# Hybrid-attention transformer trunk with gated feed-forward blocks in split precision

A Trainium2 kernel in Tile, and a series of changes to it. Each change is traced through the code, then its result is given.

The kernel runs a two-layer trunk over 512 tokens of width 1024, with attention mixing and feed-forward blocks of 22 hidden tiles of 128 rows each. Every fp32 operand of a large product is split into a high and a low part, and `mm3`, `mm3y` and `product` issue the three matmuls of `PASS` per product into PSUM. In `ffn` the first `n_std` hidden tiles use plain gate and up products of `xn.hl`; the later ones use `gate_up`, a Strassen-type scheme that reads the quarter tiles `Quarters.build` prepared during the standard steps. The gated tiles are kept in `hs`, or in `late` and then split into `hs`, and the down projection sums all 22 for each of eight output tiles. Tiles are taken by tag from pools with fixed slot counts (`qk` 8, `b` 16, `pt` 4), and tracked reads and writes order the engines and release the slots.

## The inputs

The reference program's inputs, by name, type and shape:

~~~text
x: float32 [1, 512, 1024]
positions: int32 [1, 512]
ffn1_norm: float32 [2, 1024]
ffn1_wg: float32 [2, 1024, 2816]
ffn1_wu: float32 [2, 1024, 2816]
ffn1_wd: float32 [2, 2816, 1024]
mix_norm: float32 [2, 1024]
w_in: float32 [2, 1024, 2290]
mla_q_norm: float32 [2, 192]
mla_kv_norm: float32 [2, 128]
mla_w_uq: float32 [2, 192, 576]
mla_w_ukv: float32 [2, 128, 768]
nsa_pe_k: float32 [2, 32, 64]
nsa_pe_v: float32 [2, 32, 64]
nsa_phi_k1: float32 [2, 2048, 64]
nsa_phi_k2: float32 [2, 64, 64]
nsa_phi_v1: float32 [2, 2048, 64]
nsa_phi_v2: float32 [2, 64, 64]
diff_lq1: float32 [2, 32]
diff_lk1: float32 [2, 32]
diff_lq2: float32 [2, 32]
diff_lk2: float32 [2, 32]
diff_sub_norm: float32 [2, 64]
w_out: float32 [2, 1024, 1024]
ffn2_norm: float32 [2, 1024]
ffn2_wg: float32 [2, 1024, 2816]
ffn2_wu: float32 [2, 1024, 2816]
ffn2_wd: float32 [2, 2816, 1024]
final_norm: float32 [1024]
~~~

## The kernel

This version passes the check below. Parts that the changes do not touch are left out, as marked.

~~~python
import math
from itertools import islice
from contextlib import ExitStack
import concourse.bass as bass
import concourse.tile as tile
from concourse import mybir
from concourse._compat import with_exitstack
F32 = mybir.dt.float32
F32R = mybir.dt.float32r
BF16 = mybir.dt.bfloat16
I32 = mybir.dt.int32
AF = mybir.ActivationFunctionType
ALU = mybir.AluOpType
AX = mybir.AxisListType
P = 128
T = 512
NT = T // P
D = 1024
KD = D // P
DFF = 2816
KF = DFF // P
L = 2
EPS = 1e-6
NB = 16
WPAD = 2 * (T + 32)
A_SCALE = 96.0 ** -0.5
B_SCALE = 64.0 ** -0.5
C_SCALE = 32.0 ** -0.5
INV_A = [float.fromhex(v) for v in (
    "0x1.0000000000000p+0", "0x1.c2ef780000000p-2", "0x1.8d27600000000p-3", "0x1.5dc95a0000000p-4",
    "0x1.3411900000000p-5", "0x1.0f53860000000p-6", "0x1.ddee9e0000000p-8", "0x1.a4ee400000000p-9",
    "0x1.72ba420000000p-10", "0x1.46831a0000000p-11", "0x1.1f91f00000000p-12", "0x1.fa8b860000000p-14",
    "0x1.be21880000000p-15", "0x1.88ec200000000p-16", "0x1.5a0f4e0000000p-17", "0x1.30c94e0000000p-18")]
INV_B = [float.fromhex(v) for v in (
    "0x1.0000000000000p+0", "0x1.8d27600000000p-3", "0x1.3411900000000p-5", "0x1.ddee9e0000000p-8",
    "0x1.72ba420000000p-10", "0x1.1f91f00000000p-12", "0x1.be21880000000p-15", "0x1.5a0f4e0000000p-17")]
INV_C = [float.fromhex(v) for v in (
    "0x1.0000000000000p+0", "0x1.3411900000000p-5", "0x1.72ba420000000p-10", "0x1.be21880000000p-15")]
T_POS = [(0, 0), (1, 0), (2, 0), (1, 384)]
C_ID, C_ONE, C_BLK, C_MSK, C_CM, C_C01, C_FRQ, C_SGN, C_END = 0, 128, 256, 384, 512, 640, 768, 771, 774
PLAN = [
    ("c0", "", "f.f..fb.f..f.b.bf..bb...", "p2 p0 cl1 cl2"),
    ("c1", "c0", "f.f..b..ff.f..fbb..bb...", "lat p1 b8 cl3 an"),
    ("c2", "c1", "ff....fbf..f.bb..f.bb...", "t9 ak0 av0"),
    ("c3", "c2", "ff...f.bf.f..bbf..bb...", "b4 aq0 cn0 aq1 b5 b3"),
    ("a0", "c3", "f.bf..b.b.fb...b.", "av1"),
    ("a1", "a0", "f..bbf...bf..b.b..", "aq2 ak1 cn1 phk aq3"),
    ("a2", "a1", "f.b.fb...fb.b..b", "b6"),
    ("a3", "a2", "f...bf.b.f.b.b..b.", "fk aq4 ak2 aq5 phv bq0 bq1 b7 bq2 fv bk00"),
    ("a4", "a3", "f.fb..bfb.b.b..", "v24 v24 kv bk10"),
    ("a5", "a4", "f.bf..bb.fb....b..", "v16 pc v32 vx out"),
    ("b00", "a5", "f..bf...bf.b...b.b.", "o8 pt"),
    ("b01", "b00", "f..bf..bf.b..b..b.", "o8"),
    ("b10", "b01", "f..bf...bf.b...b.b.", "o8"),
    ("b11", "b10", "f..bf...bf.b...b.b.", "o8"),
    ("b20", "b11", "f..bf...bf.b...b.b.", "o8"),
    ("b21", "b20", "f..bf...bf.b...b.b.", "bk01 bk11 o8"),
    ("b30", "b21", "f..bf...bf.b...b.b.", "o8"),
    ("b31", "b30", "f.bf....bfb....b.b.", "o10"),
    ("b40", "b31", "f..bf...bf...bb..b.", "o6"),
    ("b41", "b40", "f..bf...bfb....b.b.", "o8"),
    ("b50", "b41", "f.bfb...fb...b.b.", "o4"),
    ("b51", "b50", "f..fb...bf.b...b.b.", "o12"),
    ("", "b51", "f.bf..b.fb..b.b.", "o8"),
]
SPARE = ('an', 'h6', 'h9', 'ho3', 'ho4', 'hq0', 'hq1', 'hq2', 'hq3', 'w0', 'w2', 'w3', 'w7')
NROW = 2
NSTD = 6
RAWS, WHLS = 4, 4
HALF = T // 2
@with_exitstack
def tile_hybrid_trunk(ctx: ExitStack, tc: tile.TileContext, I, out, dbg=None):
    nc = tc.nc
    pe, ve, sc, gp, sy = nc.tensor, nc.vector, nc.scalar, nc.gpsimd, nc.sync
    cp = ctx.enter_context(tc.tile_pool(name="cp", bufs=1))
    wp = ctx.enter_context(tc.tile_pool(name="wp", bufs=1))
    bp = ctx.enter_context(tc.tile_pool(name="bp", bufs=1))
    tp = ctx.enter_context(tc.tile_pool(name="tp", bufs=1))
    sp = ctx.enter_context(tc.tile_pool(name="sp", bufs=1))
    pp = ctx.enter_context(tc.tile_pool(name="pp", bufs=1, space=bass.MemoryType.PSUM))
    dp = ctx.enter_context(tc.tile_pool(name="dp", bufs=1, space=bass.MemoryType.DRAM))
    uid = [0]
    def nm(s):
        uid[0] += 1
        return f"{s}_{uid[0]}"
    BANKS = {"m": 3, "s": 2, "t": 2, "o": 1}
    ALL = "mstmstmo"
    turn = [0]
    def psum(tags, shape=(P, T)):
        turn[0] += 1
        tag = tags[turn[0] % len(tags)]
        return pp.tile(list(shape), F32, tag=tag, name=nm("ps" + tag), bufs=BANKS[tag])
    def btile(dt=F32R, shape=(P, 2, T)):
        return bp.tile(list(shape), dt, tag="b", name=nm("b"), bufs=NB)
    PAIRS = {"qk": 8, "pt": 4}
    def pair(tag, dt=F32R):
        return bp.tile([P, 2, T], dt, tag=tag, name=nm(tag), bufs=PAIRS[tag])
    def tmp(dt=F32, shape=(P, T)):
        return tp.tile(list(shape), dt, tag="t", name=nm("t"), bufs=6)
    def wide():
        return tp.tile([P, 1280], F32, tag="pn", name=nm("pn"), bufs=4)
    def two():
        w = wide()
        return w[:, 0:T], w[:, T:2 * T]
    def loaded(src):
        t = tp.tile([P, T], F32, tag="xin", name=nm("xin"), bufs=2)
        sy.dma_start(t, src)
        return t
    def small(shape, tag, dt=F32, bufs=2):
        return sp.tile(list(shape), dt, tag=tag, name=nm(tag), bufs=bufs)
    def f32(ap):
        return ap.bitcast(F32) if ap.dtype == F32R else ap
    def split(src, hi, lo, scale=None, eng=ve):
        high = sc.copy(hi, src) if scale is None else sc.mul(hi, src, scale)
        if scale is None:
            eng.tensor_tensor(lo, src, f32(hi), op=ALU.subtract)
        else:
            eng.scalar_tensor_tensor(lo, src, scale, f32(hi), op0=ALU.mult, op1=ALU.subtract)
        return high
    def weight_tiles():
        return (wp.tile([P, 8 * P], F32, tag="raw", name=nm("raw"), bufs=RAWS),
                wp.tile([P, 2, WPAD], F32R, tag="whl", name=nm("whl"), bufs=WHLS))
    def weights(src, rows=P, cols=8 * P, eng=gp):
        raw, hl = weight_tiles()
        sy.dma_start(raw[:rows, :cols], src)
        split(raw[:rows, :cols], hl[:rows, 0, :cols], hl[:rows, 1, :cols], eng=eng)
        return hl
    def move(dst, src):
        return sy.dma_start(f32(dst), f32(src))
    PASS = ((0, 0), (0, 1), (1, 0))
    def mm3(ps, pairs, first=True, last=True):
        n = len(pairs)
        for k, (w, x) in enumerate(pairs):
            for j, (a, b) in enumerate(PASS):
                pe.matmul(ps, w(a), x(b), start=first and k == 0 and j == 0, stop=last and k == n - 1 and j == 2)
    def rsqrt_slow(ps, mul, r):
        ms, y = tmp(), tmp()
        sc.activation(y, ps, AF.Ln, bias=epst, scale=mul)
        sc.activation(ms, ps, AF.Identity, bias=epst, scale=mul)
        sc.activation(y, y, AF.Exp, scale=-0.5)
        gp.tensor_tensor(r, y, y, op=ALU.mult)
        gp.tensor_tensor(r, r, ms, op=ALU.mult)
        sc.activation(r, r, AF.Identity, bias=halft, scale=-0.5)
        gp.tensor_tensor(r, r, y, op=ALU.mult)
        return r
    def rsqrt(ps, mul, r):
        n = ps.shape[1]
        ms, y = tmp()[:, :n], tmp()[:, :n]
        sc.activation(y, ps, AF.Ln, bias=epst, scale=mul)
        ve.tensor_scalar(ms, ps, mul, EPS, op0=ALU.mult, op1=ALU.add)
        sc.activation(y, y, AF.Exp, scale=-0.5)
        ve.scalar_tensor_tensor(r, y, -0.5, y, op0=ALU.mult, op1=ALU.mult)
        ve.tensor_tensor(r, r, ms, op=ALU.mult)
        ve.scalar_tensor_tensor(r, r, 1.5, y, op0=ALU.add, op1=ALU.mult)
        return r
    sc.preload_act_table_set("natural_log_exp_and_others")
    gains = cp.tile([P, 3 * L + 1, KD], F32, name="gains")
    sy.dma_start(gains, I["gains"])
    x0 = [t[:, j] for t in [btile(F32) for _ in range(KD // 2)] for j in range(2)]
    w0 = [weight_tiles() for _ in range(2)]
    H = 4 * P
# ... lines 162 to 167 left out
    zero = cp.tile([P, T], BF16, name="zero")
# ... lines 169 to 172 left out
    cst = cp.tile([P, C_END], F32, name="cst")
# ... lines 174 to 179 left out
    idb = cp.tile([P, P], BF16, name="idb")
    mskb = cp.tile([P, 2 * P], BF16, name="mskb")
# ... lines 182 to 184 left out
    epst = cp.tile([P, 1], F32, name="epst")
    gp.memset(epst, EPS)
    halft = cp.tile([P, 1], F32, name="halft")
    gp.memset(halft, 1.5)
    xs = [I["xT"]]
    POOLED = (1, 3, 6)
    class Normed:
        def __init__(self, gi, final=False):
            self.gi, self.final, self.hl, self.acc = gi, final, [], None
            if xs[-1] is not I["xT"] or gi:
                xs.append(dp.tile([P, KD, T], F32, name=nm("xs")))
            self.keep = xs[-1]
        def take(self, m, x, eng=sc):
            if self.keep is not I["xT"] and not self.final:
                sy.dma_start(self.keep[:, m], x)
            if not self.final:
                t = btile()
                self.high = split(x, t[:, 0], t[:, 1], gains[:, self.gi, m:m + 1])
                self.hl.append(t)
            sq = tmp()
            if eng is sc:
# ... lines 206 to 213 left out
        def place(self, m):
            if not self.final:
                return tmp()
            if m % 2 == 0:
                self.pair = btile(F32)
            self.hl.append(self.pair[:, m % 2])
            return self.hl[-1]
        def begin(self, part):
            self.sum = psum(ALL)[:, part]
            pe.matmul(self.sum, ones, self.acc[:, part], start=True, stop=False)
        def end(self, x, part):
            n = part.stop - part.start
            sq = tmp()[:, part]
            sc.activation(sq, x[:, part], AF.Square)
            pe.matmul(self.sum, ones, sq, start=False, stop=True)
            rs = rsqrt(self.sum, 1.0 / D, small([P, T], "rstd")[:, part])
            for m in range(0, KD, 2):
                o = wide()[:, :2 * n].rearrange("p (m t) -> p m t", m=2)
                for j in range(2):
                    if m + j in POOLED:
                        gp.tensor_tensor(o[:, j], self.hl[m + j][:, part], rs, op=ALU.mult)
                    else:
                        ve.scalar_tensor_tensor(o[:, j], self.hl[m + j][:, part], gains[:, self.gi, m + j:m + j + 1], rs, op0=ALU.mult, op1=ALU.mult)
                sy.dma_start(out[:, m:m + 2, part], o)
        def total(self, product, tags="o"):
            self.sum = psum(tags)
            product(self.sum, ones, self.acc, start=True, stop=True)
    tabs = dp.tile([3, 2, P, T], F32, name="tabs")
    def rotary():
        pos_i = tmp(I32)
        sy.dma_start(pos_i, I["positions"].broadcast_to([P, T]))
        pos = tmp()
        ve.tensor_copy(pos, pos_i)
        c1 = 6.28125
        c2 = float.fromhex("0x1.fb4p-10")
        c3 = 2 * math.pi - c1 - c2
        for g in range(3):
            n, r = two()
            ve.tensor_scalar(r, pos, cst[:, C_FRQ + g:C_FRQ + g + 1], None, op0=ALU.mult)
            ve.tensor_scalar(n, r, 1.0 / (2 * math.pi), 12582912.0, op0=ALU.mult, op1=ALU.add)
            ve.tensor_scalar(n, n, -12582912.0, None, op0=ALU.add)
            for c in (c1, c2, c3):
                ve.scalar_tensor_tensor(r, n, -c, r, op0=ALU.mult, op1=ALU.add)
            ve.tensor_scalar(r, r, 3.1415925, -3.1415925, op0=ALU.min, op1=ALU.max)
            s, h = two()
            sc.activation(s, r, AF.Sin)
            sc.activation(h, r, AF.Sin, scale=0.5)
            ve.tensor_scalar(s, s, cst[:, C_SGN + g:C_SGN + g + 1], None, op0=ALU.mult)
            ve.tensor_tensor(h, h, h, op=ALU.mult)
            ve.tensor_scalar(h, h, -2.0, 1.0, op0=ALU.mult, op1=ALU.add)
            sy.dma_start(tabs[g, 0], h)
            sy.dma_start(tabs[g, 1], s)
    last_silu = [None]
    def halves_of(src):
        n = src.shape[1]
        hl = wp.tile([P, 2, WPAD], F32R, tag="whl", name=nm("whl"), bufs=WHLS)
        split(src, hl[:, 0, :n], hl[:, 1, :n])
        return hl
    class Quarters:
        def __init__(self, xn, rs):
            self.xn, self.rs = xn, rs
            self.b11 = [btile(shape=(P, 2, 2, HALF)) for _ in range(2)]
            self.b2, self.th, self.tl = [], [], []
        def build(self, j):
            xq = pair("qk", F32)
            for i in range(2):
                k = j + 4 * i
                ve.scalar_tensor_tensor(xq[:, i], loaded(self.xn.keep[:, k]), gains[:, self.xn.gi, k:k + 1], self.rs, op0=ALU.mult, op1=ALU.mult)
            b11, b12, b21, b22 = (xq[:, i, h * HALF:(h + 1) * HALF] for i in range(2) for h in range(2))
            t = wide()[:, :4 * HALF].rearrange("p (n t) -> p n t", n=4)
            ve.tensor_tensor(t[:, 0], b11, b12, op=ALU.subtract)
            ve.scalar_tensor_tensor(t[:, 1], b22, -1.0, t[:, 0], op0=ALU.mult, op1=ALU.subtract)
            ve.tensor_tensor(t[:, 2], b12, b22, op=ALU.subtract)
            ve.tensor_tensor(t[:, 3], b21, t[:, 1], op=ALU.add)
            o = self.b11[j // 2]
            split(b11, o[:, 0, j % 2], o[:, 1, j % 2])
            b2 = pair("qk") if j < 2 else btile()
            split(xq[:, 1], b2[:, 0], b2[:, 1])
            self.b2.append(b2)
            th, tl = ((bp.tile([P, 4, HALF], F32R, tag="qk", name=nm("qk"), bufs=PAIRS["qk"]) for _ in range(2)) if j < 2 else
                      (btile(shape=(P, 4, HALF)) for _ in range(2)))
            split(t, th, tl)
            self.th.append(th)
            self.tl.append(tl)
        def first(self, j, b):
            return self.b11[j // 2][:, b, j % 2]
        def low(self, h):
            return lambda j, b: self.b2[j][:, b, h * HALF:(h + 1) * HALF]
        def sum(self, n):
            return lambda j, b: (self.tl if b else self.th)[j][:, n]
    def product(ps, w, c0, x, first, last):
        for j in range(4):
            for i, (a, b) in enumerate(PASS):
                mm(ps, w[:, a, c0 + j * P:c0 + (j + 1) * P], x(j, b), start=first and i == j == 0, stop=last and j == 3 and i == 2,
                   skip_group_check=not first)
    def gate_up(wgu, l, f, xq):
        rg, ru = (wp.tile([P, 8 * P], F32, tag="raw", name=nm("raw"), bufs=RAWS) for _ in range(2))
        sy.dma_start(rg, wgu[l, f, 0])
        sy.dma_start(ru, wgu[l, f, 1])
        H = 4 * P
        a11, a12, a21, a22 = rg[:, :H], rg[:, H:], ru[:, :H], ru[:, H:]
        st = wide()[:, :2 * H]
        s2, s3 = st[:, :H], st[:, H:]
        w1 = halves_of(rg)
        ve.tensor_tensor(s3, a11, a21, op=ALU.add)
        ve.tensor_tensor(a21, a21, a22, op=ALU.add)
        ve.tensor_tensor(s2, a21, a11, op=ALU.add)
        w2 = halves_of(st)
        w3 = halves_of(ru)
        ve.tensor_tensor(a12, a12, s2, op=ALU.add)
        w4 = halves_of(a12)
        v1, v2, v3 = (psum(ALL)[:, :HALF] for _ in range(3))
        t1, t2 = tmp(), tmp()
        x1, q, r, w = t1[:, :HALF], t1[:, HALF:], t2[:, :HALF], t2[:, HALF:]
        g, u = two()
        product(v1, w1, 0, xq.first, True, True)
        sc.copy(x1, v1)
        product(v3, w1, H, xq.low(0), True, True)
        ve.tensor_tensor(g[:, :HALF], v3, x1, op=ALU.add)
        product(v1, w2, 0, xq.sum(1), False, True)
        sc.copy(q, v1)
        product(v2, w2, H, xq.sum(2), True, True)
        sc.copy(w, v2)
        product(v1, w3, 0, xq.sum(0), False, True)
        sc.copy(r, v1)
        ve.tensor_tensor(u[:, HALF:], w, r, op=ALU.subtract)
        product(v2, w3, H, xq.sum(3), False, True)
        ve.tensor_tensor(u[:, :HALF], v2, q, op=ALU.subtract)
        product(v1, w4, 0, xq.low(1), False, True)
        sc.activation(g[:, :HALF], g[:, :HALF], AF.Silu)
        last_silu[0] = sc.activation(g[:, HALF:], v1, AF.Silu)
        return g, u
    def ffn(l, xn, wgu, wd, nxt, hook=None, begin=None):
        rs = None
        hs, late = [], []
        def slot():
            n = len(late)
            late.append((late[-1][0], 1) if n % 2 else (pair("qk", F32) if n < 4 else btile(F32), 0))
            return late[n][0][:, n % 2]
        n_std = NSTD + (1 if begin else 0)
        for f in range(KF):
            if f >= n_std:
                g, u = gate_up(wgu, l, f, xq)
                ve.tensor_tensor(slot(), u, g, op=ALU.mult)
                continue
            pss = []
            for j in range(2):
                if f == 0 and begin:
                    pss = begin(xn, psum(ALL), psum(ALL))
                    break
                w = weights(wgu[l, f, j], eng=ve)
                pj = psum(ALL)
                mm3(pj, [((lambda a, k=k: w[:, a, k * P:(k + 1) * P]), (lambda b, k=k: xn.hl[k][:, b])) for k in range(KD)])
                pss.append(pj)
            if rs is None:
                xn.total(pe.matmul, ALL)
                rs = rsqrt(xn.sum, 1.0 / D, small([P, T], "rstd"))
                xq = Quarters(xn, rs)
            g, u = two()
            ve.tensor_tensor(g, pss[0], rs, op=ALU.mult)
            last_silu[0] = sc.activation(g, g, AF.Silu)
            ve.tensor_tensor(u, pss[1], rs, op=ALU.mult)
            if f < 4:
                ve.tensor_tensor(u, u, g, op=ALU.mult)
                ht = pair("pt")
                split(u, ht[:, 0], ht[:, 1])
                hs.append(ht)
            else:
                ve.tensor_tensor(slot(), u, g, op=ALU.mult)
            if f >= n_std - 5 and f < n_std - 1:
                xq.build(f - n_std + 5)
        for h, j in late:
            ht = pair("qk") if len(hs) % 3 == 2 else btile()
            split(h[:, j], ht[:, 0], ht[:, 1])
            hs.append(ht)
        if nxt.final:
            with tc.issue_after(last_silu[0].ins):
                sc.preload_act_table_set("natural_log_exp_and_others")
        for m in range(KD):
            if m == 2 and hook:
                hook()
            x = loaded(xn.keep[:, m])
            xo = nxt.place(m)
            ends = nxt.final and m == KD - 1
            ws = []
            for part in (slice(0, T // 2), slice(T // 2, T)) if ends else (slice(0, T),):
                py = psum(ALL)[:, part]
                for c0 in range(0, KF, 8):
                    n = min(8, KF - c0)
                    if c0 // 8 == len(ws):
                        ws.append(weights(wd[l, m, :, c0 * P:(c0 + n) * P], cols=n * P, eng=ve))
                    w = ws[c0 // 8]
                    mm3(py, [((lambda a, k=k: w[:, a, k * P:(k + 1) * P]),
                              (lambda b, k=k: hs[c0 + k][:, b, part])) for k in range(n)],
                        first=c0 == 0, last=c0 + n == KF)
                if ends:
                    nxt.begin(part)
                ve.scalar_tensor_tensor(xo[:, part], py, 0.5, x[:, part], op0=ALU.mult, op1=ALU.add)
                if ends:
                    nxt.end(xo, part)
            if not ends:
                nxt.take(m, xo)
    def begin(xn, *pss):
        for k in range(KD):
            xn.take(k, x0[k], gp)
            for j in range(2):
                raw, hl = w0[j]
                if k % 4 == 0:
                    c = slice(k * P, k * P + H)
                    with tc.issue_after(xn.high.ins):
                        split(raw[:, c], hl[:, 0, c], hl[:, 1, c])
                mm3(pss[j], [((lambda a: hl[:, a, k * P:(k + 1) * P]), (lambda b: xn.hl[k][:, b]))], k == 0, k == KD - 1)
        return pss
    SWAP16 = [(i + 16) % 32 for i in range(32)]
    SWAP8 = [i + 8 if i < 8 else i - 8 if i < 16 else i for i in range(32)]
    SWAP4 = [i + 4 if i < 4 else i - 4 if i < 8 else i for i in range(32)]
    def rope(src, cos, sin, swap, r0=0, r1=P, eng=gp):
        t, sw = tmp()[r0:r1], tmp()[r0:r1]
        ve.stream_shuffle(sw, src, swap)
        ve.tensor_tensor(t, src, cos[r0:r1], op=ALU.mult)
        eng.tensor_tensor(sw, sw, sin[r0:r1], op=ALU.mult)
        eng.tensor_tensor(t, t, sw, op=ALU.add)
        return t
    def tables(g, by):
        t = btile(F32)
        for j in range(2):
            gp.tensor_tensor(t[:, j], loaded(tabs[g, j]), by, op=ALU.mult)
        return t[:, 0], t[:, 1]
    def mm(*args, **kw):
        return tc.keep_in_program_order(pe.matmul(*args, **kw))
    def mm3y(ps, pairs):
        n = len(pairs)
        for k, (w, x) in enumerate(pairs):
            for j, (a, b) in enumerate(PASS):
                mm(ps, w(a), x(b), start=k == j == 0, stop=k == n - 1 and j == 2)
                yield
    def turn_tile(dst, src, idn):
        return tc.keep_in_program_order(pe.transpose(dst, src, idn))
    def scores(passes, out):
        w = wide()
        pn = [w[:, 0:128], w[:, 128:384], w[:, 384:768], w[:, 768:1280]]
        sm = small([P, NT], "sm", bufs=4)
        for tiles in ((1, 0), (2,), (3,)):
            bank = psum("s")
            m = P * len(tiles)
            part, c = {}, 0
            for i in tiles:
# ... lines 461 to 474 left out
    def turned(pn, pt):
        for b in range(3):
# ... lines 477 to 485 left out
            t = pair("pt") if b < 2 else tp.tile([P, 2, 2 * P], F32R, tag="pt2", name=nm("pt2"), bufs=2)
            split(bank[:, :n], t[:, 0, :n], t[:, 1, :n])
            pt.append(t)
            yield
    def weigh(po, pt, v, first, last):
        for j in range(NT):
            b, c = T_POS[j]
            ph, pl = (pt[b][:, k, c:c + T - j * P] for k in range(2))
            mm(po[:, j * P:], v[:, j], ph, start=first and j == 0, stop=False, skip_group_check=True)
            mm(po[:64, j * P:], v[:, j, 0:64], pl, start=False, stop=last and j == NT - 1, skip_group_check=True)
            if j == 0:
                yield
        yield
    def fold(po, dst):
        sc.copy(dst, po[64:128])
        ve.tensor_tensor(dst, po[0:64], dst, op=ALU.add)
    def scale_rows(pn, f):
        for i in range(NT):
            if i < NROW:
                sc.mul(pn[i], pn[i], f[:, i:i + 1])
            else:
                ve.tensor_scalar(pn[i], pn[i], f[:, i:i + 1], None, op0=ALU.mult)
# ... lines 508 to 511 left out
        def work(upto):
            nonlocal done
            while queue and (done < upto or queue[0][1] == 0):
                if next(queue[0][0], queue) is queue:
                    queue.pop(0)
                else:
                    done += queue[0][1]
# ... lines 519 to 533 left out
    def mix(l, xn, nxt):
# ... lines 535 to 538 left out
        S = {}
        ot = [None] * 8
        def norm():
            xn.total(mm)
            with tc.issue_after(table_set.ins):
                rs.append(rsqrt(xn.sum, 1.0 / D, small([P, T], "rstd")))
        def norm_token():
            ps = psum("t")
            for i in range(NT):
                turn_tile(ps[:, i * 32:(i + 1) * 32], rs[0][:32, i * P:(i + 1) * P], ident[:32, :32])
            rn = small([P, NT], "rn")
            ve.tensor_copy(rn, ps[:, :P].rearrange("p (i c) -> p i c", i=NT)[:, :, 0])
            rs.append(rn)
        def project(c, done, eng=gp):
            w = weights(I["w_in"][l, c], eng=ve if "w%d" % c in SPARE else eng)
            pj = psum("m")
            yield from mm3y(pj, [((lambda a, k=k: w[:, a, k * P:(k + 1) * P]), (lambda b, k=k: xg[k][:, b])) for k in range(KD)])
            done(pj)
        def project2(c0, c1):
            cs = []
            for c in (c0, c1):
                w = weights(I["w_in"][l, c], eng=ve)
                cs.append((c, w, psum("m")))
            for part in (range(KD - 1), range(KD - 1, KD)):
                for c, w, pj in cs:
# ... lines 564 to 571 left out
        def scaled(pj, by):
            t = tmp()
            ve.tensor_tensor(t, pj, by, op=ALU.mult)
            return t
        def halves(t, scale=None, eng=ve):
            hl = btile()
            n = t.shape[0]
            split(t, hl[:n, 0], hl[:n, 1], scale, eng)
            return hl
        def park(t):
            d = dp.tile([P] + list(t.shape[1:]), F32, name=nm("park"))
            sy.dma_start(d, f32(t))
            return d
        def values(w2, key, eng=gp):
            w = [weights(w2[l, p], eng=eng) for p in range(2)]
            v = S[key] = [btile(shape=(P, NT, 2, P)) for _ in range(2)]
            for i in range(NT):
                if i % 2 == 0:
# ... lines 590 to 593 left out
                if i % 2:
                    for j in (i - 1, i):
                        for c in range(2):
                            src = pj[:, (j % 2 * 2 + c) * P:(j % 2 * 2 + c + 1) * P].rearrange("p (h d) -> p h d", h=2)
                            split(src, v[c][:, j, :, 0:64], v[c][:, j, :, 64:128], rs[1][:, j:j + 1])
        def gathered(po, n, s):
            if s == 0:
                S["of"] = tmp()
            fold(po, S["of"][64 * s:64 * s + 64])
            if s == 1:
                ot[n] = halves(S["of"], eng=gp if "ho%d" % n in SPARE else ve)
# ... lines 605 to 619 left out
        def c_done(c, eng=gp):
            def done(pj):
                if "tab" not in S:
                    c_init()
                S[c] = park(halves(rope(pj, *S["tab"], SWAP4, eng=eng), C_SCALE if c < 14 else None))
            return done
        def c_load(h):
            a, s = h // 2, h % 2
            qk = S["cqk", h] = [pair("qk"), pair("qk")]
            for c in range(2):
                src = S[12 + 2 * c + a][64 * s:64 * s + 64].rearrange("(m r) j n -> j r m n", m=2)
                for j in range(3):
                    move(qk[c][32 * j:32 * j + 32], src[PASS[j][1 - c]])
        def c_front(h):
            qk = S["cqk", h]
            pns = []
            for m in range(2):
                o = []
                yield from scores([(qk[0][:96, m], qk[1][:96, m])], o)
                ve.reciprocal(o[1], o[1])
                pns.append(o)
            (p1, s1), (p2, s2) = pns
            ve.tensor_scalar(s2, s2, S["nlam"], None, op0=ALU.mult)
# ... lines 643 to 659 left out
        def c_norm(a):
            pj = psum("t")
            mm(pj, blk, S["csq"], start=True, stop=True)
            of = S["cof"]
            ve.tensor_tensor(of, of, (rsqrt_slow if "cn" in SPARE else rsqrt)(pj, 1.0 / 64, tmp()), op=ALU.mult)
            ot[a] = park(halves(of, S["dn"]))
            yield
        def a_query0(pj):
            mg = S["mg"]
            t = scaled(pj, rs[0])
            q = S["aq0"] = tmp()
            sc.activation(q, t, AF.Square)
            S["ca0"] = halves(t, mg[:, 0:1])
        def a_query1(pj):
            mg = S["mg"]
            t = S["at1"] = scaled(pj, rs[0])
            q = tmp()
            sc.activation(q[:64], t[:64], AF.Square)
            gp.tensor_tensor(S["aq0"][:64], S["aq0"][:64], q[:64], op=ALU.add)
            ca1 = S["ca1"] = halves(t[:64], mg[:64, 1:2])
            kp = rope(t[64:96], loaded(tabs[0, 0]), loaded(tabs[0, 1]), SWAP16, 64, 96)
            split(kp, ca1[64:96, 0], ca1[64:96, 1])
        def a_norm():
            pq = psum("t")
            mm(pq, ones, S["aq0"], start=True, stop=True)
            rq = (rsqrt_slow if "an" in SPARE else rsqrt)(pq, 1.0 / 192, tmp())
            ta = S["ta"] = btile(F32)
            ve.tensor_scalar(ta[0:64, 0], rq[0:64], A_SCALE, None, op0=ALU.mult)
            for j in range(2):
# ... lines 689 to 699 left out
        def a_latent0(pj):
            mg = S["mg"] = small([P, 3], "mg")
            sy.dma_start(mg, I["mla_g"][l])
            t = S["at2"] = scaled(pj, rs[0])
            q = S["aq2"] = tmp()
            sc.activation(q, t, AF.Square)
        def a_latent1():
            t = S["at2"]
            pk = psum("t")
            mm(pk, ones, S["aq2"], start=True, stop=True)
            rk = (rsqrt_slow if "al" in SPARE else rsqrt)(pk, 1.0 / P, tmp())
            ve.scalar_tensor_tensor(t, t, S["mg"][:, 2:3], rk, op0=ALU.mult, op1=ALU.mult)
            S["ca2"] = halves(t)
            yield
        def a_weights(a):
            if ("wa", a) not in S:
                S["wa", a] = weights(I["w_a%d" % a][l], cols=(640, 768, 512)[a], eng=ve if "wa%d" % a in SPARE else gp)
            return S["wa", a]
        def a_values(a):
            ca2, w, n = S["ca2"], a_weights(a), a + 1
            v = S["av", a] = bp.tile([P, NT, 2, P], F32R, tag="qk", name=nm("qk"), bufs=PAIRS["qk"])
            vs = [v]
            if a:
                S["av", 2] = btile(shape=(P, NT, 2, P))
                vs.append(S["av", 2])
            for i in range(NT):
                if i * n % NT == 0:
# ... lines 727 to 729 left out
                if (i + 1) * n % NT == 0:
                    t = NT // n
                    p5 = pj.rearrange("p (i a h d) -> p i a h d", i=t, a=n, h=2)
                    for j, v in enumerate(vs):
                        split(p5[:, :, j], v[:, i + 1 - t:i + 1, :, 0:64], v[:, i + 1 - t:i + 1, :, 64:128])
        def a_keys(a):
            ca1, ca2, w = S["ca1"], S["ca2"], a_weights(a)
            pk = psum("m")
            yield from mm3y(pk, [((lambda c: w[:, c, 384:512]), (lambda b: ca2[:, b]))])
            for j in range(2):
                k = S["ak", 2 * a + j] = pair("qk")
                split(pk[64 * j:64 * j + 64], k[0:64, 0], k[0:64, 1])
                move(k[64:96], ca1[64:96])
        def a_query(h):
            a, s = h // 2, h % 2
            w, ca0, ca1, ta = a_weights(a), S["ca0"], S["ca1"], S["ta"]
            q = S["aq", h] = pair("qk")
            pj = psum("m")
            yield from mm3y(pj[:96], [((lambda c: w[:, c, 96 * s:96 * s + 96]), (lambda b: ca0[:, b])),
# ... lines 749 to 753 left out
            gp.tensor_tensor(t[64:96], t[64:96], sw[64:96], op=ALU.add)
            split(t[:96], q[:96, 0], q[:96, 1], eng=gp if "hq%d" % h in SPARE else ve)
        def a_front(h):
            q, k = S["aq", h], S["ak", h]
            o = []
            yield from scores([(q[:96, b], k[:96, c]) for c, b in PASS], o)
            pn, sm = S["a", h] = o
            ve.reciprocal(sm, sm)
            scale_rows(pn, sm)
        def a_back(h):
            a, s = h // 2, h % 2
            pt = []
            yield from turned(S["a", h][0], pt)
            po = psum("o")
            yield from weigh(po, pt, S["av", a][:, :, s], True, True)
            gathered(po, 2 + a, s)
            if s == 1 and a < 2:
                ot[2 + a] = park(ot[2 + a])
        def b_rope(c):
            def done(pj):
                if "tabb" not in S:
                    S["tabb"] = tables(1, rs[0])
                S["b", c] = park(halves(rope(pj, *S["tabb"], SWAP8), B_SCALE if c < 6 else None, gp if "h%d" % c in SPARE else ve))
            return project(c, done)
        def b_token():
            def done(pj):
                S["b", 9] = park(halves(scaled(pj, rs[0]), eng=gp if "h9" in SPARE else ve))
            return project(9, done)
        def compress(n):
# ... lines 783 to 785 left out
            ph = small([64, 2, 32], "peh", F32R, bufs=1)
            split(pt, ph[:, 0], ph[:, 1])
            xt = wp.tile([P, 2, WPAD], F32R, tag="whl", name=nm("whl"), bufs=WHLS)
            k = xt.rearrange("p j (g n) -> p j g n", g=2)
# ... lines 790 to 800 left out
            y = S["y", n] = small([68, P], "cy", bufs=1)
            sc.copy(y, pj[:68, :P])
        def compressed(n):
            pj = psum("m")
            turn_tile(pj[:, :68], S["y", n], ident[:68, :68])
            p3 = pj[:, :68].rearrange("p (g n) -> p g n", g=2)
            y1 = small([64, 2, 34], "y1", bufs=1)
            sc.copy(y1, p3[64:128])
            bias = small([64, 1], "cb")
            ve.tensor_tensor(bias, p3[0:64, 0, 32:33], y1[:, 0, 33:34], op=ALU.add)
# ... lines 811 to 818 left out
            zh = S["z", n] = small([64, 2, 64], "czh", F32R)
            split(z.rearrange("p g c -> p (g c)"), zh[:, 0], zh[:, 1])
            yield
        def b_queries(i):
            q = pair("qk")
            src = S["b", 3 + i].rearrange("(s d) j n -> j d s n", s=2)
            for j in range(2):
                move(q[64 * j:64 * j + 64], src[j])
            S["q", 2 * i], S["q", 2 * i + 1] = q[:, 0], q[:, 1]
        def compressed0():
# ... lines 829 to 832 left out
            kc = S["kc"] = small([P, 2, 2, 32], "kc", F32R, bufs=1)
            split(pj[:, :64].rearrange("p (g c) -> p g c", g=2), kc[:, :, 0], kc[:, :, 1])
            pj = psum("m")
            for g in range(2):
                yield from mm3y(pj[:32, 64 * g:64 * g + 64], [((lambda a: zv[:, a, 32 * g:32 * g + 32]), (lambda b: p2h[:64, b, 128:192]))])
            vc = small([32, 2, P], "vc", F32R, bufs=1)
            split(pj[:32, :P].rearrange("p (g d) -> p g d", g=2), vc[:, :, 0:64], vc[:, :, 64:128])
            vca = S["vca"] = small([P, 6, P], "vca", F32R, bufs=1)
            gp.memset(f32(vca), 0.0)
# ... lines 842 to 844 left out
        def compressed1():
            kc = S["kc"]
            S["ct"] = []
            for i0 in (0, 2):
                t = tmp()
                S["ct"].append(t)
                t4 = t[:, :384].rearrange("p (i h c) -> p i h c", i=2, h=6)
                for i in range(2):
# ... lines 853 to 868 left out
        def compressed2():
            pca = S["pca"] = [btile(), btile()]
            cb = [psum("t"), psum("t")]
            for i in range(NT):
                t, o, r = S["ct"][i // 2], i * P, i % 2 * 192
                turn_tile(cb[0][:, o:o + P], t[:, r:r + P], ident)
                turn_tile(cb[1][:64, o:o + P], t[:, r + P:r + 192], ident)
            split(cb[0], pca[0][:, 0], pca[0][:, 1])
            split(cb[1][:64], pca[1][:64, 0], pca[1][:64, 1])
            yield
        def b_keys(c, g):
            k = S["k", c, g] = btile()
            for d in range(2):
                S["last"] = move(k[64 * d:64 * d + 64], S["b", 6 + c][64 * g:64 * g + 64])
        def b_front(h, c):
            k = S["k", c, h // 3]
            o = []
            yield from scores([(S["q", h], k[:, j]) for j in range(2)], o)
            pn, sm = S["b", h, c] = o
            ve.reciprocal(sm, sm)
            ve.tensor_tensor(sm, sm, S["gate"][:, :, 3 * h + 1 + c], op=ALU.mult)
            scale_rows(pn, sm)
# ... lines 891 to 904 left out
        def out_init():
            S["x"] = []
            with tc.issue_after(S["last"].ins):
                for i in range(4):
                    t = btile()
                    move(t, ot[i])
                    ot[i] = t
                for m in range(0, KD, 2):
                    t = btile(F32)
                    sy.dma_start(t, xn.keep[:, m:m + 2])
                    S["x"] += [t[:, 0], t[:, 1]]
        def out_part(m, c0, tags="m"):
            x = S["x"]
            w = weights(I["w_out"][l, m, :, c0 * P:(c0 + 4) * P], cols=4 * P, eng=ve if c0 or "wo" in SPARE else gp)
            py = psum(tags)
            yield from mm3y(py, [((lambda a, k=k: w[:, a, k * P:(k + 1) * P]), (lambda b, k=k: ot[c0 + k][:, b])) for k in range(4)])
            ve.tensor_tensor(x[m], py, x[m], op=ALU.add)
            if c0:
                nxt.take(m, x[m])
        def do(f, *args):
            f(*args)
            return
            yield
# ... lines 928 to 935 left out
        V = values(I["w_vb"], "bv", ve if "wv" in SPARE else gp)
        O = (st for m in range(KD) for st in out_part(m, 0))
        ITEMS = {
# ... lines 939 to 947 left out
        for front, back, order, items in PLAN:
            run = lambda f, t: f and {"c": c_front, "a": a_front, "b": b_front, "C": c_back, "A": a_back, "B": b_back}[t](*map(int, f[1:]))
            todo = []
            for it in items.split():
                name = it.rstrip("0123456789")
                arg = it[len(name):]
                todo.append((*ITEMS[name](*(map(int, arg) if name == "bk" else [int(arg)] if arg else [])), 1)[:3])
            period(front and run(front, front[0]), back and run(back, back[0].upper()), todo, order)
        for _ in O:
# ... lines 957 to 976 left out
def _consts():
# ... lines 978 to 990 left out
    for g, (inv, per) in enumerate(((INV_A, 32), (INV_B, 64), (INV_C, 32))):
        n = len(inv)
        for p in range(P):
            r = p % per
# ... lines 995 to 998 left out
def _lay(inputs):
# ... lines 1000 to 1010 left out
    B, C = 352, 352 + 1170
# ... lines 1012 to 1043 left out
def kernel(**inputs):
    import numpy as _np
    import concourse.bacc as _bacc
    import concourse.tile as _tile
    from concourse import mybir as _mybir
    from concourse.bass_utils import run_bass_kernel_spmd as _run
    nc = _bacc.Bacc("TRN2", target_bir_lowering=False, num_devices=1, dynamic_dma_scratch_size=1024)
    arrays, args = {}, {}
    for name, a in _lay(inputs).items():
        arrays[f"in_{name}_dram"] = a
        args[name] = nc.dram_tensor(f"in_{name}_dram", a.shape, _mybir.dt.from_np(a.dtype), kind="ExternalInput").ap()
    out = nc.dram_tensor("out_0_dram", (P, KD, T), F32, kind="ExternalOutput").ap()
# ... lines 1056 to 1061 left out
~~~

## The check

Each version is built for the chip and then run in the instruction-level simulator with its race detector on. The run must end, and the outputs must be finite and agree with the reference within bounds. A version can fail by a data race (a PSUM bank conflict among them), a semaphore race, a deadlock, NaN or inf, wrong values, a read of memory that it has not written, or a refusal by the build. The simulator fills memory that was never written with NaN and refuses most reads of bytes that still belong to an earlier tile. Tile gives a tile its slot at its first write; tiles of one tag take their slots in the order in which the code first writes them, while other ready work may be reordered; a deadlock over slots is found when the kernel is built.

## Change 1, to the kernel above

~~~diff
--- before.py
+++ after.py
@@ -280,7 +280,7 @@
                 k = j + 4 * i
                 ve.scalar_tensor_tensor(xq[:, i], loaded(self.xn.keep[:, k]), gains[:, self.xn.gi, k:k + 1], self.rs, op0=ALU.mult, op1=ALU.mult)
             b11, b12, b21, b22 = (xq[:, i, h * HALF:(h + 1) * HALF] for i in range(2) for h in range(2))
-            t = wide()[:, :4 * HALF].rearrange("p (n t) -> p n t", n=4)
+            t = bp.tile([P, 4, HALF], F32, tag="qk", name=nm("qk"), bufs=PAIRS["qk"])
             ve.tensor_tensor(t[:, 0], b11, b12, op=ALU.subtract)
             ve.scalar_tensor_tensor(t[:, 1], b22, -1.0, t[:, 0], op0=ALU.mult, op1=ALU.subtract)
             ve.tensor_tensor(t[:, 2], b12, b22, op=ALU.subtract)
~~~

The change takes the scratch tile `t` of `Quarters.build` from the `qk` tag of `bp` instead of from `wide()`. Two things are to be checked: whether `t` keeps the shape and bytes that the `split` into `th` and `tl` reads, and whether at each first write of `t` one of the eight `qk` slots is free beside `xq`, `b2`, `th`, `tl` and the `slot()` pairs.

The new `t` is `[P, 4, HALF]` in F32, 4 × 256 = 1024 words per partition, which is the size of a `pair("qk")` tile and the range `split(t, th, tl)` reads. Shape and bytes hold.

Under `qk`, builds 0 and 1 each keep `b2`, `th` and `tl`: six slots, read by `product` until the last `gate_up`. With `begin`, `n_std` is 7 and builds run at `f` = 2 to 5. At `f` = 4, `slot()` takes the seventh slot before `xq.build(2)`, whose `xq` takes the eighth. The write of `t[:, 0]` then asks for a ninth. With `n_std` 6 the same count is met at `f` = 4 in `xq.build(3)`.

No holder can leave. `xq` is released after its readers, and the first of these is the blocked write of `t[:, 0]`. The six quarter tiles wait for `gate_up` products that also need the `th` and `tl` of this build, which are split from `t`. The `slot()` pair is read in the loop over `late`, after every `gate_up`. The circle is closed and the build stops in deadlock.

Verdict: it deadlocks.

Result: the version deadlocked.

~~~text
DeadlockException: Deadlock detected!
Tile cz_820_5189 (needed by I-5190, InstMemset from kernel.py::812) is waiting for a slot of tag 'cz' of pool 'sp' (bufs=1); all of that tag's slots are held by cz_773_4980.
Tile vca_2398_15262 (needed by I-15263, InstMemset from kernel.py::841) is waiting for a slot of tag 'vca' of pool 'sp' (bufs=1); all of that tag's slots are held by vca_856_5369.
Tile pe_2265_14642 (needed by I-14643, InstDMACopy from kernel.py::785) is waiting for a slot of tag 'pe' of pool 'sp' (bufs=1); all of that tag's slots are held by pe_789_5040.
Tile peh_790_5042 (needed by I-5043, InstTensorCopy from kernel.py::114) is waiting for a slot of tag 'peh' of pool 'sp' (bufs=1); all of that tag's slots are held by peh_724_4751.
[cut]
~~~

## Change 2, to the kernel above

~~~diff
--- before.py
+++ after.py
@@ -65,7 +65,7 @@
 ]
 SPARE = ('an', 'h6', 'h9', 'ho3', 'ho4', 'hq0', 'hq1', 'hq2', 'hq3', 'w0', 'w2', 'w3', 'w7')
 NROW = 2
-NSTD = 6
+NSTD = 5
 RAWS, WHLS = 4, 4
 HALF = T // 2
 @with_exitstack
@@ -346,15 +346,15 @@
     def ffn(l, xn, wgu, wd, nxt, hook=None, begin=None):
         rs = None
         hs, late = [], []
-        def slot():
-            n = len(late)
-            late.append((late[-1][0], 1) if n % 2 else (pair("qk", F32) if n < 4 else btile(F32), 0))
-            return late[n][0][:, n % 2]
         n_std = NSTD + (1 if begin else 0)
         for f in range(KF):
             if f >= n_std:
                 g, u = gate_up(wgu, l, f, xq)
-                ve.tensor_tensor(slot(), u, g, op=ALU.mult)
+                if len(late) % 2 == 0:
+                    hp = pair("qk", F32) if len(late) < 4 else btile(F32)
+                h = hp[:, len(late) % 2]
+                late.append(h)
+                gp.tensor_tensor(h, u, g, op=ALU.mult)
                 continue
             pss = []
             for j in range(2):
@@ -373,18 +373,21 @@
             ve.tensor_tensor(g, pss[0], rs, op=ALU.mult)
             last_silu[0] = sc.activation(g, g, AF.Silu)
             ve.tensor_tensor(u, pss[1], rs, op=ALU.mult)
+            gp.tensor_tensor(u, u, g, op=ALU.mult)
             if f < 4:
-                ve.tensor_tensor(u, u, g, op=ALU.mult)
                 ht = pair("pt")
                 split(u, ht[:, 0], ht[:, 1])
                 hs.append(ht)
             else:
-                ve.tensor_tensor(slot(), u, g, op=ALU.mult)
+                if f == 4:
+                    hp = pair("qk", F32)
+                late.append(hp[:, f - 4])
+                sc.copy(late[-1], u)
             if f >= n_std - 5 and f < n_std - 1:
                 xq.build(f - n_std + 5)
-        for h, j in late:
+        for h in late:
             ht = pair("qk") if len(hs) % 3 == 2 else btile()
-            split(h[:, j], ht[:, 0], ht[:, 1])
+            split(h, ht[:, 0], ht[:, 1])
             hs.append(ht)
         if nxt.final:
             with tc.issue_after(last_silu[0].ins):
~~~

The change lowers `NSTD` to 5, replaces `slot()` by inline `hp` pairs, and forms the gated products on `gp`, copying later standard ones with `sc.copy`. Two things are to be checked: whether every half of `hp` is filled once and in order across the standard and `gate_up` steps, and whether the `qk` and `b` slots suffice with `xq.build` starting one step earlier.

With `begin`, `n_std` is 6: `f` = 4 and 5 fill `hp[:, 0]` and `hp[:, 1]`, and `f` = 6 finds `len(late)` 2 and takes a new pair. Without it `n_std` is 5: `f` = 4 fills `hp[:, 0]`, and `gate_up` at `f` = 5 finds `len(late)` 1 and fills `hp[:, 1]` of that pair. Both give 18 halves in `f` order. Standard steps split or copy a `u` already multiplied on `gp`; `gate_up` steps multiply once into `h`. All these operands are in SBUF, as the Trainium skill's page "PSUM — Partial Sum Buffer" requires of GpSimd.

Builds run at `f` = 1 to 4 or 0 to 3, and `xq` and `rs` are set at `f` = 0 before the first. Under `qk`, builds 0 and 1 keep six slots. With `begin`, `hp` and the last `xq` make eight at `f` = 4; that `xq` is released before the second `hp` pair at `f` = 6. Under `b`, eight `xn.hl`, two `b11` and six tiles of builds 2 and 3 make 16. `xn.hl` ends with the standard steps, and the seven later `hp` pairs then make 8 + 7 = 15.

Verdict: it passes the check.

Result: the version passed the check.

## Change 3, on top of change 2

~~~diff
--- before.py
+++ after.py
@@ -373,8 +373,8 @@
             ve.tensor_tensor(g, pss[0], rs, op=ALU.mult)
             last_silu[0] = sc.activation(g, g, AF.Silu)
             ve.tensor_tensor(u, pss[1], rs, op=ALU.mult)
-            gp.tensor_tensor(u, u, g, op=ALU.mult)
             if f < 4:
+                ve.tensor_tensor(u, u, g, op=ALU.mult)
                 ht = pair("pt")
                 split(u, ht[:, 0], ht[:, 1])
                 hs.append(ht)
~~~

The change removes the `gp` product of `u` and `g` made for every standard `f` and puts a `ve` product inside the `f < 4` branch. Two things are to be checked: whether `u` in the `f < 4` branch is complete before `split` reads it, and whether the `u` that `sc.copy` places in `late[-1]` is the gated product that the down projection needs.

In the `f < 4` branch the `ve` product writes `u` from `u` and `g`, and `split(u, ht[:, 0], ht[:, 1])` reads `u` on the scalar and vector engines after it through the tracked dependency. `g` holds the SiLU by then. The four `pt` tiles get one gate factor each, so this place holds.

In the other branch the code is `late.append(hp[:, f - 4])` and `sc.copy(late[-1], u)`. In the version it starts from, the `gp` product stood before the `if` and served both branches. Now the last write of `u` before the copy is `ve.tensor_tensor(u, pss[1], rs, op=ALU.mult)`, which is the normalised up projection alone. `g` is computed and has no reader in this branch. `n_std` is 5, or 6 with `begin`, so `f` = 4, and with `begin` also `f` = 5, store an ungated tile.

The loop over `late` splits these halves into `hs[4]`, and with `begin` also `hs[5]`, unchanged, and every `py` adds them against the `wd` weights. All memory read is written and ordered, but the feed-forward sum lacks SiLU on those 128-row tiles and the outputs are wrong.

Verdict: it gives wrong values.

Result: the version gave wrong values.

~~~text
output 0 (1, 512, 1024): relative error 9.599e-01 (under 2e-2 is asked for); farthest at (0, 81, 940): 14.695990562438965 for -22.183183670043945
~~~

## Change 4, to the kernel above

~~~diff
--- before.py
+++ after.py
@@ -65,7 +65,7 @@
 ]
 SPARE = ('an', 'h6', 'h9', 'ho3', 'ho4', 'hq0', 'hq1', 'hq2', 'hq3', 'w0', 'w2', 'w3', 'w7')
 NROW = 2
-NSTD = 6
+NSTD = 5
 RAWS, WHLS = 4, 4
 HALF = T // 2
 @with_exitstack
~~~

The change lowers `NSTD` from 6 to 5, so one more `f` goes through `gate_up` and the `xq.build` calls start one step earlier. Two things are to be checked: whether `slot()` still pairs its halves correctly where the standard steps give way to `gate_up`, and whether `xq`, `rs` and enough `qk` and `b` slots are available at each earlier `xq.build`.

`slot()` counts by `len(late)` alone: an even `n` takes a new tile, and an odd `n` reuses `late[-1][0]` with half 1. Without `begin`, `n_std` is 5: the standard step `f` = 4 takes `n` = 0, and `gate_up` at `f` = 5 takes `n` = 1 in the same pair. With `begin`, `n_std` is 6: `f` = 4 and 5 fill that pair, and `f` = 6 opens the next. Both calls multiply `u` by `g` once, and 18 halves enter `late` in `f` order.

The builds run at `f` = 0 to 3, or 1 to 4 with `begin`. The `if rs is None` block sets `rs` and `xq` at `f` = 0, ahead of the build call in that same step, and all four builds precede the first `gate_up` at `f` = `n_std`.

Under `qk`, builds 0 and 1 keep six slots. With `begin`, the `slot()` pair and the last `xq` reach eight at `f` = 4; without it, `xq` is at most the seventh. The second pair, at `f` = 6, is the eighth once that `xq` is released. Under `b`, eight `xn.hl`, two `b11` and six tiles of builds 2 and 3 reach exactly 16. The seven later `slot()` tiles come after `xn.hl` is released: 8 + 7 = 15.

Verdict: it passes the check.

Result: the version passed the check.
